# A change to a kernel

A Trainium2 kernel in Tile for eight cores. Each change is traced through the code before it is run; then its result is given, and at the end why.

## The inputs

From the reference program:

~~~python
D_MODEL = 2048
BATCH = 1
SEQ = 256
DEPTH = 1
MEM_LEN = 256
CHUNK = 64
EPS = 1e-6
GLA_HEADS = 4
GLA_DK = D_MODEL // 16
GLA_DV = D_MODEL // 8
GLA_QK = GLA_HEADS * GLA_DK
GLA_V = GLA_HEADS * GLA_DV
GLA_RANK = 16
GLA_TAU = 16.0
GDN_HEADS = 8
GDN_DK = D_MODEL // 16
GDN_DV = D_MODEL // 16
GDN_QK = GDN_HEADS * GDN_DK
GDN_V = GDN_HEADS * GDN_DV
CONV_W = 4
XA_HEADS = 4
XA_DH = D_MODEL // 8
XA_W = XA_HEADS * XA_DH
N_BRANCH = 3
D_FF = ((8 * D_MODEL // 3 + 255) // 256) * 256
IN_SIZES = (GLA_QK, GLA_QK, GLA_V, GLA_RANK, GLA_V,
            2 * GDN_QK + GDN_V, GDN_HEADS, GDN_HEADS, GDN_V,
            XA_W, N_BRANCH * D_MODEL)
W_IN_COLS = sum(IN_SIZES)
kernel_name = "hybrid_gla_gdn_memxattn_macaron"
~~~

The reference program's inputs, by name, type and shape, before any split over the cores:

~~~text
x: bfloat16 [1, 256, 2048]
mem: bfloat16 [1, 256, 2048]
n_ffn1_pre: bfloat16 [1, 2048]
w_ffn1_gu: bfloat16 [1, 2048, 11264]
w_ffn1_down: bfloat16 [1, 5632, 2048]
n_ffn1_post: bfloat16 [1, 2048]
n_mix_pre: bfloat16 [1, 2048]
w_in: bfloat16 [1, 2048, 14368]
gla_w_lr2: bfloat16 [1, 16, 512]
gla_b_lr: bfloat16 [1, 512]
gla_norm: bfloat16 [1, 256]
gdn_conv: bfloat16 [1, 4, 3072]
gdn_a_log: bfloat16 [1, 8]
gdn_dt_bias: bfloat16 [1, 8]
gdn_norm: bfloat16 [1, 128]
mem_norm: bfloat16 [1, 2048]
w_mem_kv: bfloat16 [1, 2048, 2048]
w_up_gla: bfloat16 [1, 1024, 2048]
w_up_gdn: bfloat16 [1, 1024, 2048]
w_up_xa: bfloat16 [1, 1024, 2048]
w_out: bfloat16 [1, 2048, 2048]
n_mix_post: bfloat16 [1, 2048]
n_ffn2_pre: bfloat16 [1, 2048]
w_ffn2_gu: bfloat16 [1, 2048, 11264]
w_ffn2_down: bfloat16 [1, 5632, 2048]
n_ffn2_post: bfloat16 [1, 2048]
~~~

## The kernel

This version passes the check below. Parts that the changes do not touch are left out, as marked.

~~~python
import ml_dtypes
import numpy as np
import concourse.bass as bass
from concourse import mybir
BF = mybir.dt.bfloat16
F32 = mybir.dt.float32
OP = mybir.AluOpType
AF = mybir.ActivationFunctionType
AX = mybir.AxisListType
GROUPS = [list(range(8))]
D = 2048
EPS = 1e-6
FF = 5632
FC = 704
SQ = 128 ** -0.5
BIG = float(2.0 ** 52)
WINDOW = 1.2e6
ALL = ("core_a", "core_b", "hbm")
def input_shard_spec():
    return {
        "w_ffn1_down": (None, ALL, None),
        "w_ffn2_down": (None, ALL, None),
        "w_out": (None, ALL, None),
        "w_mem_kv": (None, None, ALL),
        "w_up_gla": (None, None, ALL),
        "w_up_gdn": (None, None, ALL),
        "w_up_xa": (None, None, ALL),
    }
# ... lines 29 to 34 left out
    def off_upper(b):
        return ((j // (2 * b)) == (f // (2 * b))) & ((j // b) % 2 == 0) & ((f // b) % 2 == 1)
# ... lines 37 to 49 left out
def kernel(tc, ins, outs):
    nc = tc.nc
    out = outs[0]
    POOL, SP = nc.gpsimd, nc.sync
    rec = {"buf": None}
    def size(ap):
        return int(np.prod(ap.shape[1:]))
    def issue(eng, cost, fn):
        if rec["buf"] is None:
            return fn()
        rec["buf"].append((eng, cost, fn))
    class Engine:
        def __init__(self, name, eng, fixed, rate):
            self.name, self.eng, self.fixed, self.rate = name, eng, fixed, rate
        def __getattr__(self, op):
            f = getattr(self.eng, op)
            def call(*a, **k):
                o = k["out"] if "out" in k else a[0]
                return issue(self.name, self.fixed + self.rate * size(o), lambda: f(*a, **k))
            return call
    PE = nc.tensor
    DVE = Engine("DVE", nc.vector, 0.07, 0.0009)
    ACT = Engine("ACT", nc.scalar, 0.12, 0.00085)
    def tt(o, a, b, op, eng=None):
        return (eng or DVE).tensor_tensor(out=o, in0=a, in1=b, op=op)
    def ts(o, a, s1, s2, op0, op1=None, eng=None):
        if op1 is None:
            return (eng or DVE).tensor_scalar(out=o, in0=a, scalar1=s1, scalar2=None, op0=op0)
        return (eng or DVE).tensor_scalar(out=o, in0=a, scalar1=s1, scalar2=s2, op0=op0, op1=op1)
    def stt(o, a, s, b, op0, op1):
        return DVE.scalar_tensor_tensor(out=o, in0=a, scalar=s, in1=b, op0=op0, op1=op1)
    tab = {"load": None, "acts": []}
    def order(after, before):
        tc.add_manual_dep(
            after.ins, before.ins.name,
            mybir.DependencyInfo(mybir.DependencyClass.NoSync, mybir.DependencyReason.SCHED_ONLY),
            reason="table")
    def table(name):
        ld = nc.scalar.preload_act_table_set(name)
        for a in tab["acts"]:
            order(ld, a)
        tab["load"], tab["acts"] = ld, []
    def act(o, a, f, **kw):
        def go():
            r = nc.scalar.activation(out=o, in_=a, func=f, **kw)
            if f in (AF.Exp, AF.Ln, AF.Silu):
                order(r, tab["load"])
                tab["acts"].append(r)
            return r
        return issue("ACT", 0.12 + 0.00085 * size(o), go)
    def mm(o, l, r, start=True, stop=True):
        return issue("PE", max(0.03, size(r) * 0.000514 * (4 if r.dtype == F32 else 1)),
                     lambda: PE.matmul(o, lhsT=l, rhs=r, start=start, stop=stop))
    def transpose(o, a, e):
        return issue("PE", max(0.03, size(o) * 0.000514), lambda: PE.transpose(o, a, e))
    def rsqrt(o, a, scale=1.0, tmp=None):
        t = o if tmp is None else tmp
        act(t, a, AF.Ln, scale=scale, bias=epsc[:])
        act(o, t, AF.Exp, scale=-0.5)
    def sigmoid(o, a, shape, tmp=None):
        if callable(tmp):
            n = int(np.prod(shape[1:]))
            t = tmp("sgt", [128, 384], F32)[0:shape[0], 0:n]
            if len(shape) == 3:
                t = t.rearrange("p (a b) -> p a b", a=shape[1])
        else:
            t = tmp
        ts(t, a, -40.0, None, OP.max)
        act(t, t, AF.Exp, scale=-1.0)
        act(t, t, AF.Ln, bias=1.0)
        act(o, t, AF.Exp, scale=-1.0)
    pools = [
        tc.sbuf_pool(name="sb", bufs=1),
        tc.psum_pool(name="ps", bufs=1),
    ]
    sb = pools[0].__enter__()
    psp = pools[1].__enter__()
    def T(name, shape, dt=BF, tag=None, **kw):
        return sb.tile(shape, dt, name=name, tag=tag or name, **kw)
    turn = {}
    def bank(shape, dt, which):
        n = turn.get(which, 0)
        turn[which] = n + 1
        b = int(which[n % len(which)])
        return psp.tile(shape, dt, name="ps", tag="b%d" % b)
    def acc(shape, dt=F32, which="01"):
        return bank(shape, dt, which)
    def small(shape, dt=F32, which="67"):
        return bank(shape, dt, which)
    order_pe = tc.manual_schedule(engines={mybir.EngineType.PE, mybir.EngineType.Activation, mybir.EngineType.DVE})
    order_pe.__enter__()
# ... lines 141 to 147 left out
    def arrive(name):
        while name not in done:
            what, cost, slot = loads[landed["n"]]
            landed["n"] += 1
            landed["t"] = max([landed["t"]] + [done[m] for m in slot if m in done]) + cost
            done[what] = landed["t"] + 0.5
        return done[name]
    def wdma(o, i, cost=None, name=None, slot=()):
        d = SP.dma_start(out=o, in_=i)
        n = int(np.prod(o.shape)) * 2 * (1 if cost is None else cost)
        if pace["on"]:
            left = WINDOW - n
            for e, m in reversed(wd):
                if left < m:
                    tc.add_manual_dep(
                        d.ins, e.ins.name,
                        mybir.DependencyInfo(mybir.DependencyClass.Sync, mybir.DependencyReason.DATA),
                        reason="pace")
                    break
                left -= m
        wd.append((d, n))
        if name is not None:
            loads.append((name, n / 0.31e6, slot))
        return d
    table("natural_log_exp_and_others")
    xt = [T("xt%d" % t, [128, D]) for t in range(2)]
    def load_x(kt):
        if kt == 3:
            wdma(cst[:, 128:], cdram[:, 128:])
        if kt not in (0, 1, 3, 5):
            return
        c = (kt + 1) // 2
        for t in range(2):
            wdma(xt[t][:, c * 512:(c + 1) * 512], ins["x"][0, t * 128:(t + 1) * 128, c * 512:(c + 1) * 512])
    NC_ = 9 * 128 + 240
# ... lines 183 to 193 left out
    xo = T("xo", [128, 2, 256])
    for h in range(2):
        POOL.dma_start(out=xo[:, h, :], in_=ins["x"][0, bass.ds(cp * 16 + h * 128, 16), :].rearrange("a (g i) -> g a i", g=8))
    v2 = T("v2", [16, 128])
    DVE.memset(v2[:], 0.0)
    for s in range(3):
        POOL.dma_start(out=v2[4 * s:4 * s + 4, :], in_=ins["gdn_conv"][0, :, bass.ds(cp * 128 + s * 1024, 128)])
    POOL.dma_start(out=v2[12:13, :], in_=ins["gla_b_lr"][0:1, bass.ds(hg * 128, 128)])
    POOL.dma_start(out=v2[13:14, :], in_=ins["gla_norm"][0:1, bass.ds(eh * 128, 128)])
    POOL.dma_start(out=v2[14:15, :], in_=ins["gdn_norm"][0:1, :])
    wlr2 = T("wlr2", [16, 128])
    POOL.dma_start(out=wlr2[:], in_=ins["gla_w_lr2"][0, :, bass.ds(hg * 128, 128)])
    gsc = T("gsc", [128, 2])
    POOL.dma_start(out=gsc[:, 0:1], in_=ins["gdn_a_log"][0, bass.ds(cp, 1)].partition_broadcast(128))
    POOL.dma_start(out=gsc[:, 1:2], in_=ins["gdn_dt_bias"][0, bass.ds(cp, 1)].partition_broadcast(128))
    def load_gu(w, name, before=None):
        wgu = [T("%s%d" % (name, g), [128, 4, 2, FC], tag="g%d" % g) for g in range(4)]
        for kt in range(16):
            if before is not None:
                before(kt)
            wdma(wgu[kt // 4][:, kt % 4], w[0, kt * 128:(kt + 1) * 128, :].rearrange("p (g c) -> p g c", g=2)[:, :, bass.ds(ps_ * FC, FC)],
                 None, "%s%d" % (name, kt), (("pd1", "pd1", "pr1", "pr1")[kt // 4],))
        return wgu
    wgu = load_gu(ins["w_ffn1_gu"], "wgu", load_x)
    def load_dn(w, name):
        t = [T("%s%d" % (name, n), [128, 2, D], tag="N%d" % n) for n in (0, 2, 1)]
        for k in (0, 1, 2, 3, 4, 5):
            r = 64 if k == 5 else 128
            wdma(t[k // 2][0:r, k % 2, :], w[0, k * 128:k * 128 + r, :], None, name + str(k), ("gu%d" % (0, 2, 1)[k // 2],))
        return lambda k: t[k // 2][:, k % 2, :]
    wdn = load_dn(ins["w_ffn1_down"], "wdn")
    pace["on"] = True
    loads.clear()
    memt = [None, None]
    eye, upper, ones = (cst[:, 128 * n:128 * n + 128] for n in range(3))
    nb16l = cst[:, 384:512]
    mstack = cst[:, 512:1024].rearrange("p (a b) -> p a b", a=4)
    onD = T("onD", [128, 2, 128])
    DVE.memset(onD[:, 0, :], 1.0 / 256)
    DVE.memset(onD[:, 1, :], 1.0 / 128)
    pt = small([128, 128], BF)
    transpose(pt[:, 0:32], vrow[:], eye[0:32, 0:32])
    vcol = T("vcol", [128, 32], F32)
    DVE.tensor_copy(vcol[:], pt[:, 0:32])
    pre1, gmem = vcol[:, 0:16], vcol[:, 16:32]
    xw = T("xw", [128, 16, 256], tag="A8")
    def transposed(g, dst, src, gains, which="67"):
        p = small([128, 4, 256], BF, which)
        for d in range(4):
            k = 4 * g + d
            for t in range(2):
                transpose(p[:, d, t * 128:(t + 1) * 128], src[t][:, k * 128:(k + 1) * 128], eye)
        for d in range(4):
            k = 4 * g + d
            if d % 2 == 0:
                ts(dst[:, k, :], p[:, d, :], gains[:, k:k + 1], None, OP.mult)
            else:
                act(dst[:, k, :], p[:, d, :], AF.Copy, scale=gains[:, k:k + 1])
    def row_stats(src, name, which="67"):
        col = T(name + "c", [128, 2], F32)
        row = T(name + "r", [128, 256], F32, tag="rowst")
        for t in range(2):
            junk = T("junk", [128, D], BF, tag="wup0")
            act(junk[:], src[t][:], AF.Square, accum_out=col[:, t:t + 1])
        rsqrt(col[:], col[:], scale=1.0 / D)
        yield row
        p = small([128, 256], F32, which)
        for t in range(2):
            cb = T("cb", [128, 128], F32, tag="yw", bufs=2)
            ts(cb[:], onesf, col[:, t:t + 1], None, OP.mult)
            mm(p[:, t * 128:(t + 1) * 128], cb[:], eyef)
        DVE.tensor_copy(row[:], p[:])
    def wg(kt, m, g):
        return wgu[kt // 4][:, kt % 4, g, m * 128:(m + 1) * 128]
    def pack_tail(name):
        wtl = T(name, [128, 16, 2, 64], tag="w_r")
        for g in range(4):
            DVE.tensor_copy(wtl[:, 4 * g:4 * g + 4], wgu[g][:, :, :, 640:704])
        return lambda kt: wtl[:, kt].rearrange("p g c -> p (g c)")
    actT = [T("actT", [128, 6, 256])]
    class Gu:
        def __init__(self, rhs, t0, n, tail):
            self.acc = [bank([128, 2, n], F32, "%d" % m) for m in range(5)] + [None]
            self.rhs, self.t0, self.n, self.tail, self.wtail = rhs, t0, n, tail, None
        def step(self, m, kt):
            for g in range(2 if m < 5 else 1):
                w = wg(kt, m, g) if m < 5 else self.wtail(kt)
                mm(self.acc[m][:, g, :], w, self.rhs(kt), start=kt == 0 and g == 0,
                   stop=kt == 15 and g == (1 if m < 5 else 0))
        def outer(self, kts):
            for kt in kts:
                for m in range(5):
                    self.step(m, kt)
        def last(self, kts, rB=None):
            for m in (0, 1, 5, 2, 3, 4):
                if m == 5:
                    self.acc[5] = bank([128, 1, self.n], F32, self.tail)
                for kt in kts if m < 5 else range(16):
                    self.step(m, kt)
                for lo in range(0, self.n, 256 if m < 4 else 128):
                    self.gate(m, slice(lo, min(self.n, lo + (256 if m < 4 else 128))), rB)
                yield
        def gate(self, m, c, rB):
            n = c.stop - c.start
            o = slice(self.t0 + c.start, self.t0 + c.stop)
            g = T("gs", [128, 256], F32, bufs=2)[:, 0:n]
            u = T("us", [128, 256], BF, tag="sq", bufs=2)[:, 0:n] if rB is not None and m < 5 else None
            r = 128 if m < 5 else 64
            pg = self.acc[m][:, 0, c]
            if rB is not None:
                tt(g, pg, rB[:, o], OP.mult)
                act(g[0:r], g[0:r], AF.Silu)
                if m < 5:
                    tt(u, self.acc[m][:, 1, c], rB[:, o], OP.mult)
            else:
                sigmoid(g[0:r], pg[0:r], [r, n], tmp=g[0:r])
                tt(g[0:r], g[0:r], pg[0:r], OP.mult)
            if m == 5:
                up = g[64:128] if rB is not None else pg[64:128]
                tt(actT[0][0:64, m, o], g[0:64], up, OP.mult)
            else:
                tt(actT[0][:, m, o], g, u if rB is not None else self.acc[m][:, 1, c], OP.mult)
    def down(h, wk, banks):
        ps = [bank([128, 512], F32, b) for b in banks]
        for k in (0, 1, 5, 2, 3, 4):
            r = 64 if k == 5 else 128
            for b in range(4):
                mm(ps[b][:], actT[0][0:r, k, h * 128:(h + 1) * 128], wk(k)[0:r, b * 512:(b + 1) * 512],
                   start=k == 0, stop=k == 4)
            yield
        for b in range(4):
            copy_out(h, b, ps[b])
        swap(h)
    def down_blocks(h, wk, banks):
        for b in range(4):
            p = bank([128, 512], F32, banks)
            for k in (0, 1, 2, 3, 4, 5):
                r = 64 if k == 5 else 128
                mm(p[:], actT[0][0:r, k, h * 128:(h + 1) * 128], wk(k)[0:r, b * 512:(b + 1) * 512], start=k == 0, stop=k == 5)
            copy_out(h, b, p)
            yield
        swap(h)
    done = {}
    free_at = {"PE": 0.0, "DVE": 0.0, "ACT": 0.0, "X": 0.0}
    class Task:
        def __init__(self, name, gen, need=(), loose=False):
            self.name, self.gen, self.need, self.loose = name, gen, need, loose
            self.buf, self.last, self.eng, self.pe, self.over = [], 0.0, "PE", 0.0, False
        def fetch(self):
            while not self.buf and not self.over:
                if any(n not in done for n in self.need):
                    return
                self.last = max([self.last] + [done[n] for n in self.need])
                if self.need:
                    self.pe = max(self.pe, self.last)
                self.need = ()
                rec["buf"] = self.buf
                try:
                    w = next(self.gen)
                    if isinstance(w, tuple):
                        self.buf.append(("need", 0.0, w))
                    elif w:
                        self.buf.append(("join", 0.0, None))
                except StopIteration:
                    self.over = True
                    self.buf.append(("end", 0.0, None))
                rec["buf"] = None
            while self.buf and self.buf[0][0] in ("join", "need", "at"):
                k, _, w = self.buf.pop(0)
                if k == "need":
                    self.need = w
                elif k == "at":
                    self.pe = max(self.pe, arrive(w))
                    if not self.loose:
                        self.last = max(self.last, arrive(w))
                elif self.loose:
                    self.pe = max(self.pe, self.last + 0.12)
                if not self.buf:
                    return self.fetch()
        def start(self):
            if not self.buf:
                return 1e9
            e = self.buf[0][0]
            if e in ("end", "mark"):
                return self.last
            t = self.last + (0.12 if e != self.eng else 0.0 if e == "PE" else 0.06)
            if self.loose and e == "PE":
                t = self.pe
            return t if e == "X" else max(t, free_at[e])
        def emit(self):
            t = self.start()
            e, cost, fn = self.buf.pop(0)
            if e == "end":
                done[self.name] = self.last
                return False
            if e == "mark":
                done[fn] = self.last
                return True
            fn()
            self.last, self.eng = t + cost, e
            if e == "PE":
                self.pe = self.last
            if e != "X":
                free_at[e] = self.last
            return True
    def schedule(tasks):
        while tasks:
            for t in tasks:
                t.fetch()
            when = [t.start() for t in tasks]
            first = min(when)
            assert first < 1e9, [(t.name, t.need) for t in tasks]
            t = tasks[next(n for n, w in enumerate(when) if w <= first + 0.01)]
            if not t.emit():
                tasks.remove(t)
    def mark(name):
        rec["buf"].append(("mark", 0.0, name))
    def after(name):
        if rec["buf"] is not None:
            rec["buf"].append(("at", 0.0, name))
    def seq(*parts):
        for name, gen, need in parts:
            if need:
                yield tuple(need)
            yield from gen
            mark(name)
    def step(g, n=1):
        for _ in range(n):
            next(g, None)
    def run(g):
        for _ in g:
            pass
    snd = [T("snd%d" % h, [128, D]) for h in range(2)]
    rcv = [T("rcv%d" % h, [128, D]) for h in range(2)]
    def exchange(dst, src, mode, pat, h, cost=4.2):
        def go():
            with tc.collective(replica_groups=GROUPS, shared_outs=[dst], sems=1, stream="s%d" % h) as cc:
                (r,) = cc.sems
                inc = cc.remote_dma_broadcast_einops(dst, src, remote_sem=r, **{mode: pat})
                cc.wait_inc(r, inc, acquire=[dst])
        issue("X", cost, go)
    def copy_out(h, b, p):
        o = snd[h][:, b * 512:(b + 1) * 512]
        if b % 2 == 0:
            DVE.tensor_copy(o, p[:])
        else:
            ACT.copy(o, p[:])
    def swap(h):
        exchange(rcv[h][:], snd[h][:], "rearrange", "R (S a) f -> S (R a) f", h)
    usnd = [T("usnd%d" % h, [128, 256]) for h in range(2)]
    uu = [[T("u%d_%d" % (s, h), [128, 8, 256], tag="u%d" % h) for h in range(2)] for s in range(2)]
    def u_k(u, kt):
        return u[:].rearrange("p r (b g t) -> p r b g t", b=2, g=8)[:, :, kt % 2, kt // 2, :]
    def sumsq(p, col, src):
        sq = T("sq", [128, 256], BF, bufs=2)
        ss = T("ss", [128, 1], F32, bufs=4)
        act(sq[:], src, AF.Square, accum_out=ss[:])
        mm(p[:, col:col + 1], meanf, ss[:])
        r = T("rr", [128, 1], F32, bufs=4)
        rsqrt(r[:], p[:, col:col + 1])
        return r
    def post(h, wpost, res, hnew, p):
        y = p[:, 0:256]
        for g in range(8):
            mm(y, cst[:, 1152 + (7 - g) * 16:1152 + (7 - g) * 16 + 128], rcv[h][:, g * 256:(g + 1) * 256],
               start=g == 0, stop=g == 7)
        yw = T("yw", [128, 256], F32, bufs=2)
        tt(yw[:], y, wpost, OP.mult)
        yield 0.6
        r = sumsq(p, 256, y)
        stt(hnew, yw[:], r[:], res, OP.mult, OP.add)
    def prenorm(h, hcur, wpre, dst, p, which):
        hw = T("yw", [128, 256], F32, bufs=2)
        tt(hw[:], hcur, wpre, OP.mult)
        r = sumsq(p, 257, hcur)
        ub = T("sq", [128, 256], BF, bufs=2)
        ts(ub[:], hw[:], r[:], None, OP.mult)
        yield 1.2
        pt = bank([128, 256], BF, which)
        for b in range(2):
            transpose(pt[:, b * 128:(b + 1) * 128], ub[:, b * 128:(b + 1) * 128], eye)
        DVE.tensor_copy(usnd[h][:], pt[:])
        exchange(dst[:], usnd[h][:], "repeat", "R p f -> S p R f", h)
    def post_pre(h, wpost, res, hnew, wpre, dst, which):
        p = bank([128, 258], F32, which)
        yield from post(h, wpost, res, hnew[:], p)
        yield 1.6
        yield from prenorm(h, hnew[:], wpre, dst, p, which)
    h1 = [T("h1_%d" % h, [128, 256], F32) for h in range(2)]
    h2 = [T("h2_%d" % h, [128, 256], F32) for h in range(2)]
    gu = Gu(lambda kt: xw[:, kt, :], 0, 256, "5")
    for kt in range(9):
        if kt in (0, 1, 3, 5):
            transposed((kt + 1) // 2, xw, xt, pre1)
        gu.outer((kt,))
    f32c = T("f32c", [128, 4, 128], F32)
    DVE.tensor_copy(f32c[:, 0, :], eye)
    DVE.tensor_copy(f32c[:, 1:3, :].rearrange("p a b -> p (a b)"), cst[:, 128:384])
    DVE.tensor_copy(f32c[:, 3, :], cst[:, 1024:1152])
    eyef, upperf, onesf, meanf = (f32c[:, n, :] for n in range(4))
    rst = row_stats(xt, "rx", "67")
    rB = next(rst)
    gu.outer(range(9, 12))
    run(rst)
    table("silu_and_others")
    for g in (post1, post2):
        ts(g, g, 0.5, None, OP.mult)
    p2 = small([128, 128], BF)
    transpose(p2[:, 0:16], v2[:], eye[0:16, 0:16])
    v2c = T("v2c", [128, 16], F32)
    DVE.tensor_copy(v2c[:], p2[:, 0:16])
    blr, glan, gdnn = v2c[:, 12:13], v2c[:, 13:14], v2c[:, 14:15]
    ts(v2c[:, 13:15], v2c[:, 13:15], SQ, None, OP.mult)
    dg = T("dg", [128, 12, 128])
    for n in range(12):
        ts(dg[:, n, :], eye, v2c[:, n:n + 1], None, OP.mult)
    dtc = T("dtc", [128, 1], F32)
    DVE.tensor_copy(dtc[:], gsc[:, 1:2])
    gu.wtail = pack_tail("wtl")
    run(gu.last(range(12, 16), rB))
    table("natural_log_exp_and_others")
    dn = down(0, wdn, "5670")
    step(dn, 6)
    wmem = T("wmem", [128, 16, 256], tag="M")
    memt = [T("memt%d" % t, [128, D], tag="xt%d" % t) for t in range(2)]
    for t in range(2):
        wdma(memt[t][:], ins["mem"][0, t * 128:(t + 1) * 128, :])
    for k in range(0, 16, 8):
        wdma(wmem[:, k:k + 8, :], ins["w_mem_kv"][0].rearrange("(k p) c -> p k c", p=128)[:, k:k + 8, :])
    memw = T("memw", [128, 16, 256], tag="A8")
    rmst = row_stats(memt, "rm", "7")
    rM = next(rmst)
    run(dn)
    kv = T("kv", [128, 2, 256])
    def mem_kv():
        for g in range(4):
            transposed(g, memw, memt, gmem, "57")
            yield
        run(rmst)
        yield
        for b in range(2):
            p = acc([128, 256], F32, "05")
            for kt in range(16):
                mm(p[:], wmem[:, kt, b * 128:(b + 1) * 128], memw[:, kt, :], start=kt == 0, stop=kt == 15)
                if kt % 4 == 3:
                    yield
            tt(kv[:, b, :], p[:], rM[:], OP.mult)
        mark("kvc")
        exchange(kvall[:], kv[:].rearrange("p b m -> p (b m)"), "repeat", "R p f -> S p R f", 2, 7.0)
    kvall = T("kvall", [128, 8, 512], tag="A8")
    mkT = T("mkT", [128, 2, 256])
    mvT = T("mvT", [128, 2, 256])
    mv = T("mv", [128, 2, 256])
    def mem_ready():
        DVE.tensor_copy(mkT[:].rearrange("p b m -> p (b m)"), kvall[:, bass.ds(pv // 2, 1), :].rearrange("p a f -> p (a f)"))
        DVE.tensor_copy(mvT[:].rearrange("p b m -> p (b m)"), kvall[:, bass.ds(pv // 2 + 4, 1), :].rearrange("p a f -> p (a f)"))
        p = small([128, 2, 256], BF, "3")
        for b in range(2):
            for m in range(2):
                transpose(p[:, m, b * 128:(b + 1) * 128], mvT[:, b, m * 128:(m + 1) * 128], eye)
        DVE.tensor_copy(mv[:], p[:])
        yield
    win = ins["w_in"][0].rearrange("(k p) c -> p k c", p=128)
    def wcols(t, j, off, n, name):
        for k in range(0, 16, 4):
            wdma(t[:, j, k:k + 4, :], win[:, k:k + 4, bass.ds(off, n)], 256 // n, name if k == 0 else name + str(k))
        return t[:, j]
    hs = ps_ // 2
    pr = [T("wpr%d" % g, [128, 2, 16, 128], tag="g%d" % g) for g in range(3)]
    wsm = T("wsm", [128, 16, 32])
    wdma(wsm[:, :, 0:16], win[:, :, 2048:2064], 4, "sm")
    wdma(wsm[:, :, 16:32], win[:, :, 6160:6176], 4, "sm1")
    w_dk = wcols(pr[0], 0, ps_ * 128 + 4112, 128, "dk")
    w_dq = wcols(pr[0], 1, ps_ * 128 + 3088, 128, "dq")
    w_dv = wcols(pr[1], 0, ps_ * 128 + 5136, 128, "dv")
    w_lk = wcols(pr[1], 1, hs * 128 + 512, 128, "lk")
    w_lq = wcols(pr[2], 0, hs * 128, 128, "lq")
    w_lv = wcols(T("w_lv", [128, 1, 16, 256], tag="g3"), 0, hs * 256 + 1024, 256, "lv")
    w_xq = wcols(T("w_xq", [128, 1, 16, 256]), 0, hs * 256 + 7200, 256, "xq")
    w_z = wcols(pr[2], 1, ps_ * 128 + 6176, 128, "z")
    w_r = wcols(T("w_r", [128, 1, 16, 128]), 0, ps_ * 128 + 2064, 128, "r")
    wgate = [wcols(T("wgate%d" % b, [128, 1, 16, 256], tag="N%d" % b), 0, ps_ * 256 + 8224 + 2048 * b, 256, "gate%d" % b)
             for b in (0, 2, 1)]
    ea = T("ea", [128, 1], F32)
    act(ea[:], gsc[:, 0:1], AF.Exp)
    xr = T("xr", [128, 3, 3 + 256])
    DVE.memset(xr[:, :, 0:3], 0.0)
    Sg = T("Sg", [128, 256])
    Sd = T("Sd", [128, 128])
    opay = [T("opay%d" % h, [128, 384]) for h in range(2)]
    oall = [T("oall%d" % h, [128, 8, 384], tag="xt%d" % h) for h in range(2)]
    def W(name, shape, dt=F32, bufs=1, tag=None):
        return WW(0, name, shape, dt, bufs, tag)
    scr = [T("scr%d" % n, [128, w], BF, tag=t) for n, (t, w) in enumerate((("snd1", 2048), ("rcv1", 2048), ("A8", 4096)))]
    free = [[t, 0, w] for t, w in zip(scr, (2048, 2048, 2560))]
    rings = {}
    alias = {
        "PP": (("csq", ("p a b -> p (a b)",), 0), ("crs", ("p a b -> p (a b)",), 0)),
        "Xm": (("ce", ("p a b -> p (a b)",), 0), ("ce", ("p a b -> p (a b)",), 128)),
    }
    class View:
        def __init__(self, ap):
            self.ap = ap
        def __getitem__(self, k):
            return self.ap if k == slice(None) else self.ap[k]
    def carve(shape, dt):
        n = int(np.prod(shape[1:]))
        words = n * (2 if dt is F32 else 1)
        f = next(f for f in free if f[1] + words <= f[2])
        ap = f[0][0:shape[0], f[1]:f[1] + words]
        f[1] += words
        if dt is F32:
            ap = ap.bitcast(F32)
        if len(shape) == 3:
            ap = ap.rearrange("p (a b) -> p a b", a=shape[1])
        return View(ap)
    def WW(h, name, shape, dt=F32, bufs=1, tag=None):
# ... lines 611 to 613 left out
        ring = rings.setdefault(key, [0, []])
        if key in alias and not ring[1]:
            ring[1].extend(View(rings[a][1][0].ap.rearrange(*r)[:, 0:int(np.prod(shape[1:]))].rearrange("p (a b) -> p a b", a=shape[1])
                                if len(shape) == 3 else rings[a][1][0].ap.rearrange(*r)[:, lo:lo + int(np.prod(shape[1:]))])
# ... lines 618 to 622 left out
    def bh(ap, n):
        return ap.unsqueeze(1).broadcast_to([128, n, ap.shape[1]])
    gscr = scr[2][:, 2560:4096]
    gmap = {"ll": 0, "lmn": 256, "lek": 512, "lkd": 1024, "lrt": 512, "los": 0, "losq": 256}
    def WG(name, shape, dt=BF):
        n = int(np.prod(shape[1:])) * (2 if dt is F32 else 1)
        ap = gscr[:, gmap[name]:gmap[name] + n]
        if dt is F32:
            ap = ap.bitcast(F32)
        if len(shape) == 3:
            ap = ap.rearrange("p (a b) -> p a b", a=shape[1])
        return View(ap)
    class Half:
        def __init__(self, h):
            self.u = uu[0][h]
        def ut(self, kt):
            return u_k(self.u, kt)
        def feat(self, name, w, o, c0=0, n=128):
            for kt in range(16):
                if kt % 4 == 0:
                    after(name + (str(kt) if kt and name != "sm" else ""))
                mm(o, w[:, kt, c0:c0 + n], self.ut(kt), start=kt == 0, stop=kt == 15)
                if kt % 4 == 3:
                    yield
    def proj_sm(h, s):
        p = acc([32, 128])
        yield from s.feat("sm", wsm, p[:], 0, 32)
        smf = W("smf", [32, 128], F32)
        ACT.copy(smf[:], p[:])
        s.lrT = W("lrT", [16, 128], BF, bufs=2)
        DVE.tensor_copy(s.lrT[:], p[0:16, :])
        p = acc([128, 128])
        yield from s.feat("dk", w_dk, p[:])
        ACT.copy(xr[:, 1, 3 + h * 128:3 + (h + 1) * 128], p[:])
        p = acc([128, 32])
        transpose(p[:], smf[:], eyef[0:32, 0:32])
        s.smt = W("smt", [128, 32], F32, bufs=2)
        DVE.tensor_copy(s.smt[:], p[:])
    def proj_gdn(h, s):
        for n, nm, w in ((0, "dq", w_dq), (2, "dv", w_dv)):
            p = acc([128, 128])
            yield from s.feat(nm, w, p[:])
            ACT.copy(xr[:, n, 3 + h * 128:3 + (h + 1) * 128], p[:])
        yield
    def proj_gla(h, s):
        p = acc([128, 2, 128])
        yield from s.feat("lk", w_lk, p[:, 1, :])
        yield from s.feat("lq", w_lq, p[:, 0, :])
        s.lqk = W("lqk", [128, 2, 128], BF, bufs=2)
        ACT.copy(s.lqk[:], p[:])
        p = acc([128, 2, 128])
        for b in range(2):
            yield from s.feat("lv", w_lv, p[:, b, :], 128 * b)
        lvT = W("lvT", [128, 2, 128], BF)
        ACT.copy(lvT[:], p[:])
        yield 1
        p = acc([128, 256], BF)
        for b in range(2):
            transpose(p[:, b * 128:(b + 1) * 128], lvT[:, b, :], eye)
        s.lv = W("lv", [128, 256], BF, bufs=2)
        ACT.copy(s.lv[:], p[:])
    def proj_xa(h, s):
        us = T("usel", [128, 4, 256], BF, tag="actT")
        DVE.tensor_copy(us[:].rearrange("p r f -> p (r f)"),
                        s.u[:, bass.ds((pv % 2) * 4, 4), :].rearrange("p r f -> p (r f)"))
        p = acc([128, 2, 64])
        yield 1
        for b in range(2):
            for kt in range(16):
                if kt % 4 == 0:
                    after("xq" + (str(kt) if kt else ""))
                mm(p[:, b, :], w_xq[:, kt, b * 128:(b + 1) * 128],
                   u_k(us, kt), start=kt == 0, stop=kt == 15)
                if kt % 4 == 3:
                    yield
        s.xq = W("xq", [128, 2, 64], BF, bufs=2)
        ACT.copy(s.xq[:], p[:])
    def proj_z(h, s):
        p = acc([128, 2, 128])
        yield from s.feat("z", w_z, p[:, 0, :])
        yield from s.feat("r", w_r, p[:, 1, :])
        e = W("zre", [128, 2, 128], BF)
        sigmoid(e[:], p[:], [128, 2, 128], tmp=sgf())
        s.zz = W("zz", [128, 2, 128], BF, bufs=2)
        stt(s.zz[:, 0, :], p[:, 0, :], gdnn, e[:, 0, :], OP.mult, OP.mult)
        stt(s.zz[:, 1, :], p[:, 1, :], glan, e[:, 1, :], OP.mult, OP.mult)
    def gates(h, s):
        s.sg = {}
        for n, b in enumerate((0, 2, 1)):
            p = acc([128, 2, 128])
            for d in range(2):
                for kt in range(16):
                    if kt % 4 == 0:
                        after("gate%d" % b + (str(kt) if kt else ""))
                    mm(p[:, d, :], wgate[n][:, kt, d * 128:(d + 1) * 128], s.ut(kt), start=kt == 0, stop=kt == 15)
                    if kt % 4 == 3:
                        yield
            g = W("sg%d" % b, [128, 2, 128], BF, bufs=2)
            sigmoid(g[:], p[:], [128, 2, 128], tmp=sgf())
            s.sg[b] = g
            if h == 1:
                mark("gu%d" % b)
    def sgf():
        return T("sgf", [128, 2, 128], F32)[:]
    def dec(h, s):
        W = lambda *a, **k: WW(h, *a, **k)
        sm = lambda shape, dt=F32: bank(shape, dt, ("45", "67")[h])
        yield 0.7
        ba = W("ba", [128, 2])
        DVE.tensor_copy(ba[:].unsqueeze(2), s.smt[:, 16:32].rearrange("p (b a) -> p b a", b=2)[:, :, bass.ds(pv, 1)])
        s.bet = bet = W("bet", [128, 1])
        l = W("gl1", [128, 1])
        act(l[:], ba[:, 1:2], AF.Abs, bias=dtc[:])
        act(l[:], l[:], AF.Exp, scale=-1.0)
        act(l[:], l[:], AF.Ln, bias=1.0)
        mx = W("gmx", [128, 1])
        ts(mx[:], ba[:, 1:2], dtc[:], 0.0, OP.add, OP.max)
        gn = W("gn", [128, 1])
        stt(gn[:], l[:], mx[:], ea[:], OP.add, OP.mult)
        gb = W("gb", [128, 2, 128])
        ts(gb[:, 0, :], onesf, gn[:], None, OP.mult)
        sigmoid(bet[:], ba[:, 0:1], [128, 1], W)
        ts(gb[:, 1, :], onesf, bet[:], None, OP.mult)
        yield 2.6
        pg = sm([128, 3, 128])
        mm(pg[:, 0, :], gb[:, 0, :], upperf)
        mm(pg[:, 2, 0:1], upperf, gn[:])
        mm(pg[:, 1, :], gb[:, 1, :], eyef)
        s.G = G = W("Gcol", [128, 2])
        DVE.tensor_copy(G[:, 0:1], pg[:, 2, 0:1])
        ts(G[:, 1:2], pg[:, 0, 127:128], -1.0, None, OP.mult)
        Xf = W("Xf", [128, 384], tag="sgt")[:, 0:256].rearrange("p (a b) -> p a b", a=2)
        s.X = X = W("X", [128, 2, 128], BF)
        ts(Xf[:, 0, :], pg[:, 0, :], G[:, 0:1], 0.0, OP.subtract, OP.max)
        ts(Xf[:, 1, :], pg[:, 0, :], G[:, 0:1], 0.0, OP.subtract, OP.min)
        act(X[:, 0, :], Xf[:, 0, :], AF.Exp, scale=-1.0)
        act(X[:, 1, :], Xf[:, 1, :], AF.Exp)
        tt(X[:, 0, :], X[:, 0, :], upper, OP.mult)
        tt(X[:, 1, :], X[:, 1, :], nb16l, OP.mult)
        s.Xb = Xb = W("Xb", [128, 128], BF)
        tt(Xb[:], X[:, 0, :], pg[:, 1, :], OP.mult)
        if h == 1:
            s.eg = eg = W("eg", [128, 128], BF)
            act(eg[:], pg[:, 0, :], AF.Exp, scale=-1.0)
    def gdn(h, s):
        W = lambda *a, **k: WW(h, *a, **k)
# ... lines 769 to 784 left out
        sq = W("csq", [128, 2, 128], BF)
        act(sq[:], sil[:, 0:2, :], AF.Square)
        yield 3.2
        p = sm([128, 2, 128])
# ... lines 789 to 801 left out
        L = W("L", [128, 5, 128], BF)
        stt(L[:, 0, :], pk[:, 1, :], bet[:], X[:, 1, :], OP.mult, OP.mult)
        tt(L[:, 1:5, :], bh(ar[:], 4), mstack, OP.mult)
        TT = W("TT0", [128, 2, 128], BF, bufs=4, tag="TT")
        tt(TT[:], L[:, 0:2, :], bh(eye, 2), OP.add)
        at = W("at", [128, 128], BF)
        tt(at[:], pk[:, 0, :], X[:, 0, :], OP.mult)
        def update(TT, P, n):
            yield 0.7
            pu = sm([128, 2, 128])
            mm(pu[:, 0, :], TT[:, 1, :], P[:, 0, :])
            mm(pu[:, 1, :], P[:, 0, :], TT[:, 1, :])
            T2 = W("TT%d" % n, [128, 2, 128], BF, bufs=4, tag="TT")
            tt(T2[:], TT[:], pu[:], OP.add)
            return T2
# ... lines 817 to 822 left out
        for n in range(3):
# ... lines 824 to 829 left out
            P = W("P%d" % n, [128, 2, 128], BF, bufs=2, tag="PP")
            ACT.copy(P[:, 0:w, :], pp[:, 0:w, :])
            TT = yield from update(TT, P, n + 1)
            cur = P
        for n in range(3):
# ... lines 835 to 847 left out
            TT = T2
        R = W("R", [128, 128], BF)
# ... lines 850 to 883 left out
        osq = W("osq", [128, 128], BF)
        act(osq[:], po[:], AF.Square, scale=SQ)
        yield 0.7
        pr = sm([128, 128])
# ... lines 888 to 893 left out
    def gla(h, s):
# ... lines 895 to 905 left out
        P = W("lP", [128, 128])
# ... lines 907 to 926 left out
        at = W("lat", [128, 128], BF)
# ... lines 928 to 955 left out
        osq = WG("losq", [128, 2, 128], BF)
        act(osq[:], os_[:], AF.Square, scale=SQ)
        yield 0.7
        pr = sm([128, 128])
# ... lines 960 to 966 left out
    def xa(h, s):
        sm = lambda shape, dt=F32: bank(shape, dt, "3")
        yield 0.7
        pS = sm([64, 256])
        for b in range(2):
            mm(pS[:], s.xq[:, b, :], mkT[:, b, :], start=b == 0, stop=b == 1)
        mx = W("xmx", [64, 2])
        DVE.tensor_reduce(out=mx[:, 0:1], in_=pS[:], axis=AX.X, op=OP.max)
        ts(mx[:, 0:1], mx[:, 0:1], -1.0 / 16, None, OP.mult)
        P = W("xP", [64, 256], BF)
        act(P[:], pS[:], AF.Exp, scale=1.0 / 16, bias=mx[:, 0:1], accum_out=mx[:, 1:2])
        ri = W("xri", [64, 1])
        DVE.reciprocal(out=ri[:], in_=mx[:, 1:2])
        Pb = W("xPb", [64, 256], BF)
        act(Pb[:], P[:], AF.Copy, scale=ri[:])
        yield 1.8
        pt = sm([128, 2, 64], BF)
        for m in range(2):
            transpose(pt[:, m, :], Pb[:, m * 128:(m + 1) * 128], eye[0:64, 0:64])
        PT = W("xPT", [128, 2, 64], BF)
        DVE.tensor_copy(PT[:], pt[:])
        yield 0.7
        po = sm([128, 2, 64])
        for b in range(2):
            for m in range(2):
                mm(po[:, b, :], mv[:, m, b * 128:(b + 1) * 128], PT[:, m, :], start=m == 0, stop=m == 1)
        ACT.copy(opay[h][:, 256:384].rearrange("p (b t) -> p b t", b=2), po[:])
    wup = {}
    for b, (k, tag) in ((0, ("w_up_gla", "wup0")), (2, ("w_up_xa", "wup2")), (1, ("w_up_gdn", "wup1"))):
        t = T("wup%d" % b, [128, 8, 256], tag=tag)
        for k0 in (0, 4):
            wdma(t[:, k0:k0 + 4, :], ins[k][0].rearrange("(k p) c -> p k c", p=128)[:, k0:k0 + 4, :], None, "up%d%d" % (b, k0))
        wup[b] = t
    wout = T("wout", [128, 2, D], tag="M")
    for k in range(2):
        for c in (0, 1024):
            wdma(wout[:, k, c:c + 1024], ins["w_out"][0, k * 128:(k + 1) * 128, c:c + 1024], None, "out%d%d" % (k, c))
    wgu = load_gu(ins["w_ffn2_gu"], "wgv")
    wdn2 = load_dn(ins["w_ffn2_down"], "wdo")
    hv = [Half(0), Half(1)]
    snd2 = [T("sndb%d" % h, [128, D], tag="snd%d" % h) for h in range(2)]
    rcv2 = [T("rcvb%d" % h, [128, D], tag="rcv%d" % h) for h in range(2)]
    def gather(h):
        exchange(oall[h][:], opay[h][:], "repeat", "R p f -> S p R f", h, 5.0)
        yield
    def mix(h, s):
        mixT = T("mixT", [128, 2, 128])
        m = []
        for b in (0, 2, 1):
            p = acc([128, 2, 128], F32, "67" if h else "45")
            after("up%d4" % b)
            for d in range(2):
                for k in range(8):
                    if b < 2:
                        r = oall[h][:, k, 128 * b:128 * b + 128]
                    else:
                        r = oall[h][:, 2 * (k // 2):2 * (k // 2) + 2, 256 + 64 * (k % 2):320 + 64 * (k % 2)]
                    mm(p[:, d, :], wup[b][:, k, d * 128:(d + 1) * 128], r, start=k == 0, stop=k == 7)
            t = T("mx%d" % b, [128, 2, 128], BF, tag=("ce", "sil", "crs")[b])
            tt(t[:], p[:], s.sg[b][:], OP.mult)
            m.append(t)
            if b == 2:
                tt(m[0][:], m[0][:], t[:], OP.add)
            yield
        tt(mixT[:], m[0][:], m[2][:], OP.add)
        yield 0.8
        snd[h], rcv[h] = snd2[h], rcv2[h]
        after("out11024")
        for b in range(4):
            p = bank([128, 512], F32, "67" if h else "45")
            for k in range(2):
                mm(p[:], mixT[:, k, :], wout[:, k, b * 512:(b + 1) * 512], start=k == 0, stop=k == 1)
            copy_out(h, b, p)
        swap(h)
    fin = [T("fin%d" % h, [128, 8, 256], tag="u%d" % h) for h in range(2)]
    late = {}
    class Gu2:
        def __init__(self, h):
            self.h, self.u = h, uu[1][h]
            self.acc = [bank([128, 4, 128], F32, b) for b in "014"]
        def step(self, m, kt, lastkt):
            p = self.acc[m // 2]
            for g in range(2 if m < 5 else 1):
                w = wg(kt, m, g) if m < 5 else late["tail"](kt)
                mm(p[:, 2 * (m % 2) + g, :], w, u_k(self.u, kt), start=kt == 0 and m % 2 == 0 and g == 0,
                   stop=kt == 15 and m % 2 == 1 and g == (1 if m < 5 else 0))
        def gate(self, j):
            p, h = self.acc[j], self.h
            o = slice(h * 128, h * 128 + 128)
            n = 2 if j < 2 else 1
            g = T("gs", [128, 2, 128], F32, bufs=2)
            t = T("gt", [128, 2, 128], F32, bufs=1, tag="sgf")
            pv_ = p[:].rearrange("p (m g) t -> p g m t", g=2)
            sigmoid(g[:], pv_[:, 0], None, tmp=g[:])
            tt(g[:], g[:], pv_[:, 0], OP.mult)
            if n == 2:
                tt(actT[0][:, 2 * j:2 * j + 2, o], g[:], pv_[:, 1], OP.mult)
            else:
                tt(actT[0][:, 4, o], g[:, 0, :], p[:, 1, :], OP.mult)
                tt(actT[0][0:64, 5, o], g[0:64, 1, :], p[64:128, 2, :], OP.mult)
    def ffn2(h):
        g = Gu2(h)
        for kt in range(12):
            after("wgv%d" % kt)
            for m in range(5):
                g.step(m, kt, 15)
            if kt % 2:
                yield
        if h == 0:
            actT[0] = T("actT2", [128, 6, 256], tag="actT")
            late["tail"] = pack_tail("wtl2")
        after("wgv15")
        for j in range(3):
            if j < 2:
                for kt in range(12, 16):
                    for m in (2 * j, 2 * j + 1):
                        g.step(m, kt, 15)
            else:
                for kt in range(12, 16):
                    g.step(4, kt, 15)
                yield 1
                for kt in range(16):
                    g.step(5, kt, 15)
            g.gate(j)
            mark("ga%d%d" % (j, h))
            yield
        ps = [bank([128, 512], F32, b) for b in "2367"]
        for j in range(3):
            yield from wait_gate(h, j)
            for k in (2 * j, 2 * j + 1):
                after("wdo%d" % k)
                r = 64 if k == 5 else 128
                for b in range(4):
                    mm(ps[b][:], actT[0][0:r, k, h * 128:(h + 1) * 128], wdn2(k)[0:r, b * 512:(b + 1) * 512],
                       start=k == 0, stop=k == 5)
                yield
        for b in range(4):
            copy_out(h, b, ps[b])
        swap(h)
    def wait_gate(h, j):
        yield ("ga%d%d" % (j, h),)
    def finish(h):
        ho = T("ho", [128, 256], BF, tag="usnd%d" % h)
        yield from post(h, post2, h2[h][:], ho[:], bank([128, 258], F32, "5"))
        def store():
            SP.dma_start(out=out[0, h * 128:(h + 1) * 128, :], in_=fin[h][:].rearrange("p r f -> p (r f)"))
        exchange(fin[h][:], ho[:].rearrange_multi_partition("(g a) i -> g a i", g=8), "repeat", "R g a i -> S (R a) g i", h)
        issue("X", 0.0, store)
    done["dn0"] = 5.0
    schedule([
        Task("f0", finish(0), ("F0", "q1")),
        Task("f1", finish(1), ("F1", "f0")),
        Task("p0", post_pre(0, post1, xo[:, 0, :], h1[0], premix, uu[0][0], "6"), ("dn0",)),
        Task("p1", post_pre(1, post1, xo[:, 1, :], h1[1], premix, uu[0][1], "2"), ("dn1",)),
        Task("q0", post_pre(0, postmix, h1[0][:], h2[0], pre2, uu[1][0], "4"), ("m0",)),
        Task("q1", post_pre(1, postmix, h1[1][:], h2[1], pre2, uu[1][1], "5"), ("m1",)),
        Task("m0", mix(0, hv[0]), ("o0", "ga0")),
        Task("m1", mix(1, hv[1]), ("o1", "ga1", "m0")),
        Task("dn1", down(1, wdn, "1234"), (), True),
        Task("o0", gather(0), ("d0", "l0", "x0")),
        Task("o1", gather(1), ("d1", "l1", "x1")),
        Task("a0", dec(0, hv[0]), ("ps0",)),
        Task("d0", gdn(0, hv[0]), ("pd0", "a0")),
        Task("mr", mem_ready(), ("kv", "p1")),
        Task("l0", gla(0, hv[0]), ("pl0", "mr")),
        Task("x0", xa(0, hv[0]), ("px0", "mr")),
        Task("a1", dec(1, hv[1]), ("ps1",)),
        Task("d1", gdn(1, hv[1]), ("pd1", "a1", "mr")),
        Task("l1", gla(1, hv[1]), ("pl1", "l0")),
        Task("x1", xa(1, hv[1]), ("px1", "x0")),
        Task("kv", mem_kv(), (), True),
        Task("fill", seq(("ps0", proj_sm(0, hv[0]), ("p0", "kvc", "dn1")), ("pd0", proj_gdn(0, hv[0]), ()),
                         ("ps1", proj_sm(1, hv[1]), ("p1",)), ("pd1", proj_gdn(1, hv[1]), ()),
                         ("pl0", proj_gla(0, hv[0]), ()), ("px0", proj_xa(0, hv[0]), ()), ("pz0", proj_z(0, hv[0]), ()),
                         ("pl1", proj_gla(1, hv[1]), ("l0",)), ("px1", proj_xa(1, hv[1]), ()), ("pz1", proj_z(1, hv[1]), ()),
                         ("pr1", iter(()), ()),
                         ("ga0", gates(0, hv[0]), ()), ("ga1", gates(1, hv[1]), ()),
                         ("F0", ffn2(0), ("q0",)), ("F1", ffn2(1), ("q1",))), (), True),
    ])
    order_pe.__exit__(None, None, None)
    for p in reversed(pools):
        p.__exit__(None, None, None)
~~~

## The check

Each version is built for the chip and then run in the instruction-level simulator with its race detector on. The run must end, and the outputs must be finite and agree with the reference within bounds. A version can fail by a data race, a semaphore race, a deadlock, NaN or inf, wrong values, a read of memory that it has not written, or a refusal by the build. The simulator fills memory that was never written with NaN and refuses most reads of bytes that still belong to an earlier tile. Tile gives a tile its slot at its first write; tiles of one tag take their slots in the order in which the code first writes them, while other ready work may be reordered; a deadlock over slots is found when the kernel is built.

## Change 1, to the kernel above

~~~diff
--- before.py
+++ after.py
@@ -320,9 +320,9 @@
             for b in range(4):
                 mm(ps[b][:], actT[0][0:r, k, h * 128:(h + 1) * 128], wk(k)[0:r, b * 512:(b + 1) * 512],
                    start=k == 0, stop=k == 4)
+                if k == 4:
+                    copy_out(h, b, ps[b])
             yield
-        for b in range(4):
-            copy_out(h, b, ps[b])
         swap(h)
     def down_blocks(h, wk, banks):
         for b in range(4):
@@ -343,9 +343,9 @@
             while not self.buf and not self.over:
                 if any(n not in done for n in self.need):
                     return
+                if self.need:
+                    self.pe = max([self.pe] + [done[n] for n in self.need])
                 self.last = max([self.last] + [done[n] for n in self.need])
-                if self.need:
-                    self.pe = max(self.pe, self.last)
                 self.need = ()
                 rec["buf"] = self.buf
                 try:
@@ -521,18 +521,20 @@
     for k in range(0, 16, 8):
         wdma(wmem[:, k:k + 8, :], ins["w_mem_kv"][0].rearrange("(k p) c -> p k c", p=128)[:, k:k + 8, :])
     memw = T("memw", [128, 16, 256], tag="A8")
-    rmst = row_stats(memt, "rm", "7")
-    rM = next(rmst)
     run(dn)
     kv = T("kv", [128, 2, 256])
     def mem_kv():
+        rmst = row_stats(memt, "rm", "7")
         for g in range(4):
             transposed(g, memw, memt, gmem, "57")
+            if g == 1:
+                rM = next(rmst)
             yield
+        yield 1
         run(rmst)
         yield
         for b in range(2):
-            p = acc([128, 256], F32, "05")
+            p = acc([128, 256], F32, "57")
             for kt in range(16):
                 mm(p[:], wmem[:, kt, b * 128:(b + 1) * 128], memw[:, kt, :], start=kt == 0, stop=kt == 15)
                 if kt % 4 == 3:
@@ -1055,7 +1057,6 @@
             o = slice(h * 128, h * 128 + 128)
             n = 2 if j < 2 else 1
             g = T("gs", [128, 2, 128], F32, bufs=2)
-            t = T("gt", [128, 2, 128], F32, bufs=1, tag="sgf")
             pv_ = p[:].rearrange("p (m g) t -> p g m t", g=2)
             sigmoid(g[:], pv_[:, 0], None, tmp=g[:])
             tt(g[:], g[:], pv_[:, 0], OP.mult)
@@ -1099,9 +1100,9 @@
                 for b in range(4):
                     mm(ps[b][:], actT[0][0:r, k, h * 128:(h + 1) * 128], wdn2(k)[0:r, b * 512:(b + 1) * 512],
                        start=k == 0, stop=k == 5)
+                    if k == 5:
+                        copy_out(h, b, ps[b])
                 yield
-        for b in range(4):
-            copy_out(h, b, ps[b])
         swap(h)
     def wait_gate(h, j):
         yield ("ga%d%d" % (j, h),)
@@ -1125,20 +1126,20 @@
         Task("dn1", down(1, wdn, "1234"), (), True),
         Task("o0", gather(0), ("d0", "l0", "x0")),
         Task("o1", gather(1), ("d1", "l1", "x1")),
-        Task("a0", dec(0, hv[0]), ("ps0",)),
+        Task("a0", dec(0, hv[0]), ("ps0", "kvc")),
         Task("d0", gdn(0, hv[0]), ("pd0", "a0")),
         Task("mr", mem_ready(), ("kv", "p1")),
         Task("l0", gla(0, hv[0]), ("pl0", "mr")),
         Task("x0", xa(0, hv[0]), ("px0", "mr")),
-        Task("a1", dec(1, hv[1]), ("ps1",)),
+        Task("a1", dec(1, hv[1]), ("ps1", "kvc")),
         Task("d1", gdn(1, hv[1]), ("pd1", "a1", "mr")),
         Task("l1", gla(1, hv[1]), ("pl1", "l0")),
         Task("x1", xa(1, hv[1]), ("px1", "x0")),
         Task("kv", mem_kv(), (), True),
-        Task("fill", seq(("ps0", proj_sm(0, hv[0]), ("p0", "kvc", "dn1")), ("pd0", proj_gdn(0, hv[0]), ()),
+        Task("fill", seq(("ps0", proj_sm(0, hv[0]), ("p0", "dn1")), ("pd0", proj_gdn(0, hv[0]), ()),
                          ("ps1", proj_sm(1, hv[1]), ("p1",)), ("pd1", proj_gdn(1, hv[1]), ()),
                          ("pl0", proj_gla(0, hv[0]), ()), ("px0", proj_xa(0, hv[0]), ()), ("pz0", proj_z(0, hv[0]), ()),
-                         ("pl1", proj_gla(1, hv[1]), ("l0",)), ("px1", proj_xa(1, hv[1]), ()), ("pz1", proj_z(1, hv[1]), ()),
+                         ("pl1", proj_gla(1, hv[1]), ()), ("px1", proj_xa(1, hv[1]), ()), ("pz1", proj_z(1, hv[1]), ()),
                          ("pr1", iter(()), ()),
                          ("ga0", gates(0, hv[0]), ()), ("ga1", gates(1, hv[1]), ()),
                          ("F0", ffn2(0), ("q0",)), ("F1", ffn2(1), ("q1",))), (), True),
~~~

### Trace

**1. Hunks in order.**
- `down`: `copy_out` moves into the k loop at `k == 4`. Touches `snd[h]` and banks "5670" / "1234".
- `Task.fetch`: `self.pe` is taken from the needs rather than from `self.last`.
- `mem_kv`: `rmst` and `rM` move from top level into the generator, with `next(rmst)` at `g == 1` and a `yield 1` added. Touches tags `wup0`, `rowst`, `yw` and bank 7.
- `mem_kv` accumulators go from banks "05" to "57".
- `Gu2.gate`: the unused `gt` tile on tag `sgf` goes.
- `ffn2`: `copy_out` moves into the loop at `k == 5`, banks "2367".
- Tasks: `a0` and `a1` gain need `kvc`, `fill`'s ps0 loses `kvc`, and pl1 loses `l0`.

**2. `down`.** The k order is 0, 1, 5, 2, 3, 4, with `start=k == 0` and `stop=k == 4`. The copy of bank b is therefore recorded after the last of its six matmuls. At k=4, b=0 the copy reads `ps[0]`, while the next matmul writes `ps[1]`, a tile on another tag and bank. For b=3 the copy comes last, then `swap(h)`. All four 512-column pieces of `snd[h]` are written before the exchange reads them. For h=0, `step(dn, 6)` now also emits the copies, and `run(dn)` emits only the swap. No fault here.

**3. `ffn2`.** Here k runs 0 to 5 through the j loop, and `stop=k == 5` coincides with the copy condition. At j=2, k=5 each `ps[b]` is complete before its copy. `swap(h)` still follows all four. Sound.

**4. `Task.fetch`.** Every value involved is a modelled time. It decides the emission order through `start()`, while dependencies are traced from tile accesses. It can reorder the tasks' instructions but cannot skip a `need`, because the `return` on a missing name stands above it.

**5. `gt`.** `t` in `Gu2.gate` is not used by any of the lines after it. It was never written, so it never took a slot. Removal changes nothing.

**6. Moved row statistics: names.** `rM` is now a local of `mem_kv`, assigned at `g == 1` and first read by `tt(kv[:, b, :], p[:], rM[:], OP.mult)` after `run(rmst)`. The write `DVE.tensor_copy(row[:], p[:])` comes before it. `rmst` is made before the loop. Names and values hold.

**7. Moved row statistics: when are the writes traced?** Before the change, `next(rmst)` ran at top level with `rec["buf"]` None, so `issue` called `fn()` at once. Inside a task, `fetch` sets `rec["buf"] = self.buf`, so `act(junk[:], ...)` is only appended and later emitted by `schedule`. `schedule([...])` is the last major call of the kernel.

`row_stats` makes `junk = T("junk", [128, D], BF, tag="wup0")`, and `T` passes no `bufs` here, so tag `wup0` has the one slot of `sb` (bufs=1). Which other tiles use this tag? `t = T("wup%d" % b, [128, 8, 256], tag=tag)` with `("w_up_gla", "wup0")` for b=0. Its writes go through `wdma`, which calls `SP.dma_start` directly, not through `issue`. That loop runs at top level, before `schedule`.

**8. The order of first writes on tag `wup0`, by hand.**
- Before: junk of `rx` t=0, t=1; junk of `rm` t=0, t=1; then `wup[0]`. Each junk has only its Square as accessor, so each releases at once, and `wup[0]` takes the slot last and keeps it.
- After: junk of `rx` t=0, t=1; then `wup[0]`, by the DMAs for k0=0 and k0=4; then, inside `schedule`, junk of `rm` t=0, t=1.

So the Square on `memt[0]` needs the slot that `wup[0]` holds. That slot is freed only after every accessor of `wup[0]`.

**9. Could `wup[0]` be released first?** Its reader is in `mix`: `mm(p[:, d, :], wup[b][:, k, d * 128:(d + 1) * 128], r, ...)` with b=0. Task m0 needs `o0`, o0 needs `l0` and `x0`, l0 needs `mr`, and `mr` needs `kv`. Task kv is `mem_kv` itself, whose `kv[:, b, :]` writes read `rM`, which depends on `rsqrt` of `col`, written by the Squares' `accum_out`. These are also data dependencies: `mkT` and `mv` come from `kvall`, which comes from the exchange of `kv`, and `xa` writes the attention part of `opay`, which `oall` carries into `mix`.

The circle is: junk waits for the `wup[0]` release, which waits for the `mix` matmuls, which wait for `kv`, which waits for the Square into junk. In addition ACT and PE are under `manual_schedule`, so their order is the emission order, with the Squares ahead of the `mix` work.

**10. Could junk slip ahead of the `wup[0]` DMA?** Tiles of one tag are first written in the order in which the code writes them, and that order puts the `wup[0]` DMA first. Other work may be reordered, but not these two tiles. The circle therefore holds on every schedule. The left-out lines hold no part of it: the `junk` call, the `wup` loop and `mix` are all printed.

**11. Other tags in the moved block.** `rowst` holds `rxr`, whose last reads are in `gu.last`, before `schedule`; `rmr` follows it without a circle. The `yw` tag has two buffers, which `cb` shares with `post` and `prenorm`; each user's reads follow closely, and no later tile is written ahead of them at top level. `memt` sits on `xt0` / `xt1` with `oall`, whose first write is in `exchange` inside the tasks, after kv. Only `wup0` has a DMA write that overtakes.

**12. Banks "57".** `transposed` takes `turn["57"]` values 0 to 3, so 5, 7, 5, 7. The accumulators then take 5 and 7. `row_stats` uses "7" in between, after the fourth `transposed` tile has been read out. `dec` uses 4, 5 or 6, 7 and now waits for `kvc`. `dn1` uses 1 to 4 and `p0` bank 6. With bank 0 left by `mem_kv`, `proj_sm` may start on "01" before `kvc`, since `dn1` stays in its need. The bank choice is consistent.

**13. pl1 without l0.** `lqk` and `lv` have `bufs=2`, one per half, and `lvT` is a view whose accesses are tracked. `fill` emits in sequence, so banks 0 and 1 alternate as before. Nothing in the printed lines breaks here.

**14. Weighing.** The only fault found is the slot circle on tag `wup0`, and it is certain whatever the order of the tasks. A slot deadlock is found while the kernel is built, ahead of any simulation. The forecast is a deadlock: the `memt` Square into `junk` waits for `wup[0]`, whose readers depend on that Square's result.

Verdict before the run: it deadlocks (chance of passing: 4 in 100).

### Result

The version deadlocked.

~~~text
concourse.bass_interp.DeadlockException: Deadlock detected!
Tile kvall_574 (needed by I-999, InstRemoteDMABroadcastHostgenTriggerAnt from kernel.py::430) is waiting for a slot of tag 'A8' of pool 'sb' (bufs=1); all of that tag's slots are held by memw_567.
Tile oall0_646 (needed by I-1636, InstRemoteDMABroadcastHostgenTriggerAnt from kernel.py::430) is waiting for a slot of tag 'xt0' of pool 'sb' (bufs=1); all of that tag's slots are held by memt0_561.
Tile junk_779 (needed by I-800, InstActivation from kernel.py::94) is waiting for a slot of tag 'wup0' of pool 'sb' (bufs=1); all of that tag's slots are held by wup0_651.
Tile wout_660 (needed by I-661, InstDMACopy from kernel.py::156) is waiting for a slot of tag 'M' of pool 'sb' (bufs=1); all of that tag's slots are held by wmem_560.
If the tiles on a line above must be live at the same time, raise bufs= for their tag or give some of them another tag.
Core 0, ins I-669, InstDMACopy from kernel.py::156 deadlocked waiting for instruction I-661, InstDMACopy from kernel.py::156 to complete in instruction I-669
Core 0, ins I-670, InstDMACopy from kernel.py::156 deadlocked waiting for instruction I-663, InstDMACopy from kernel.py::156 to complete in instruction I-670
Core 0, ins I-674, InstDMACopy from kernel.py::156 deadlocked waiting for instruction I-671, InstDMACopy from concourse/ker
~~~

## Trying a fix

Step 8 of the trace found this fault: junk_779, needed by activation I-800, waits for tag wup0 held by wup0_651. The waits on A8, xt0 and M follow from it. The scratch needs a tag without a prefetched weight; snd0 has the same [128, D] size.

~~~diff
--- before.py
+++ after.py
@@ -254,5 +254,5 @@
         row = T(name + "r", [128, 256], F32, tag="rowst")
         for t in range(2):
-            junk = T("junk", [128, D], BF, tag="wup0")
+            junk = T("junk", [128, D], BF, tag="snd0")
             act(junk[:], src[t][:], AF.Square, accum_out=col[:, t:t + 1])
         rsqrt(col[:], col[:], scale=1.0 / D)
~~~

The rx scratch precedes snd[0]. The rm scratch follows swap(0), emitted at top level, and precedes sndb0, which mix writes after kv. Each holder of snd0 can therefore release without its successor. No space is added, and emission order stays the same. The remaining risks are a task interleaving on the two yw slots and a race that the deadlock hid; neither looks likely. Chance of passing: 83 in 100.

The patched version passed the check.

The pass confirms that the wait over `wup0` was the only fault that stopped this version in the check; it was not run on a chip. The patch cures it and keeps the whole change. It gives up a little freedom: the `rm` Squares into `junk` now wait until the exchange of `swap(0)` has read `snd[0]`, and ACT keeps its order behind them. The scratch for `rx` moved too, though it was not part of the circle; no run tested that alone.

## Why change 1 failed

The deciding rule is stated with the check: tiles of one tag are first written in the order in which the code writes them. Recorded work counts from its emission in `schedule`, while `wdma` writes at once.

Before the change, `next(rmst)` ran at top level with `rec["buf"]` None, so both `rm` scratch tiles were written ahead of `wup[0]` and released without it.

On a chip. The build stops while the instructions are being ordered, so no program exists and nothing reaches a chip.

The trace in hindsight. The forecast was right, and for the real cause. Steps 7 and 8 decided it: recorded Squares against immediate DMAs on one slot; step 9 closed the circle. The message and the passing run bear them out.

The extra lines for `A8`, `xt0` and `M` do not contradict step 11: each waiting tile comes after its holder on that tag and is held up behind the same Square.

Step 13 leaned on left-out lines: the body of `WW` is printed only in part, so "`lvT` is a view whose accesses are tracked" was partly a guess, and wrong in one word: `lvT` is a tile, not a view.

The trace named no second fault. The patched version keeps the moved `copy_out` calls, banks "57" and the changed needs, so the findings of steps 2, 3, 12 and 13 that these parts are sound hold as far as the simulator's check reaches.

To carry over. When a block moves from immediate code into a generator whose instructions are recorded and emitted later, list every tile it allocates by tag. For each tag, check whether tiles still written immediately now come first and hold its slots until work that needs the moved block's result or is ordered behind the block.
